# A change to a kernel

A Trainium2 kernel in Tile for eight cores. Each change is traced through the code before it is run; then its result is given, and at the end why.

## The reference

~~~python
import math
import jax, jax.numpy as jnp
from jax import lax
import numpy as np
D_MODEL = 2048
BATCH = 1
SEQ = 256
DEPTH = 2
GRID_W = 64
MIX_WIDTH = D_MODEL
DIFF_HEADS = 8
DIFF_QK_DIM = MIX_WIDTH // (4 * DIFF_HEADS)
DIFF_V_DIM = 2 * DIFF_QK_DIM
DIFF_W = DIFF_HEADS * DIFF_V_DIM
NA_HEADS = 8
NA_HEAD_DIM = MIX_WIDTH // (2 * NA_HEADS)
NA_W = NA_HEADS * NA_HEAD_DIM
NA_WIN_ROWS = 8
NA_WIN_COLS = 16
IN_COLS = 3 * DIFF_W + 3 * NA_W
D_FF = 4 * D_MODEL
ROPE_THETA = 10000.0
EPS = 1e-6
Q_BLOCK = 128
kernel_name = "hybrid_diffattn_natten_encoder"
def rmsnorm(x, g):
    xf = x.astype(jnp.float32)
    y = xf * lax.rsqrt(jnp.mean(xf * xf, axis=-1, keepdims=True) + EPS)
    return (y * g.astype(jnp.float32)).astype(x.dtype)
def rope_tables(seq, dim):
    inv_freq = 1.0 / (ROPE_THETA ** (jnp.arange(0, dim, 2, dtype=jnp.float32) / dim))
    ang = jnp.arange(seq, dtype=jnp.float32)[:, None] * inv_freq[None, :]
    return jnp.cos(ang), jnp.sin(ang)
def apply_rope(x, cos, sin):
    xf = x.astype(jnp.float32)
    x1, x2 = jnp.split(xf, 2, axis=-1)
    c = cos[None, :, None, None, :]
    s = sin[None, :, None, None, :]
    return jnp.concatenate([x1 * c - x2 * s, x2 * c + x1 * s], axis=-1).astype(x.dtype)
def diff_attention(q, k, v, lam, lambda_init, subln_g):
    b, s, h, _, d = q.shape
    nblk = s // Q_BLOCK
    scale = d ** -0.5
    qb = jnp.moveaxis(q.reshape(b, nblk, Q_BLOCK, h, 2, d), 1, 0)
    def block(qi):
        sc = jnp.einsum('bqhmd,bkhmd->bhmqk', qi, k).astype(jnp.float32) * scale
        p = jax.nn.softmax(sc, axis=-1)
        w = (p[:, :, 0] - lam * p[:, :, 1]).astype(v.dtype)
        return jnp.einsum('bhqk,bkhe->bqhe', w, v)
    o = lax.map(block, qb)
    o = jnp.moveaxis(o, 0, 1).reshape(b, s, h, DIFF_V_DIM)
    o = rmsnorm(o, subln_g) * (1.0 - lambda_init)
    return o.reshape(b, s, h * DIFF_V_DIM)
def neighbourhood_attention(q, k, v, rpb):
    b, s, h, d = q.shape
    rows = s // GRID_W
    kr = min(NA_WIN_ROWS, rows)
    kc = NA_WIN_COLS
    scale = d ** -0.5
    qg = q.reshape(b, rows, GRID_W, h, d)
    kg = k.reshape(b, rows, GRID_W, h, d)
    vg = v.reshape(b, rows, GRID_W, h, d)
    c = np.arange(GRID_W)
    cs = np.clip(c - kc // 2, 0, GRID_W - kc)
    col_idx = cs[:, None] + np.arange(kc)
    col_rel = col_idx - c[:, None] + (NA_WIN_COLS - 1)
    def row_block(r):
        rs = jnp.clip(r - kr // 2, 0, rows - kr)
        q_r = lax.dynamic_index_in_dim(qg, r, axis=1, keepdims=False)
        k_rows = lax.dynamic_slice_in_dim(kg, rs, kr, axis=1)
        v_rows = lax.dynamic_slice_in_dim(vg, rs, kr, axis=1)
        k_nb = k_rows[:, :, col_idx]
        v_nb = v_rows[:, :, col_idx]
        row_rel = rs + jnp.arange(kr) - r + (NA_WIN_ROWS - 1)
        bias = jnp.take(rpb, row_rel, axis=1)[:, :, col_rel]
        bias = jnp.transpose(bias, (0, 2, 1, 3)).astype(jnp.float32)
        sc = jnp.einsum('bchd,brcjhd->bhcrj', q_r, k_nb).astype(jnp.float32) * scale + bias[None]
        p = jax.nn.softmax(sc.reshape(b, h, GRID_W, kr * kc), axis=-1).reshape(b, h, GRID_W, kr, kc)
        return jnp.einsum('bhcrj,brcjhd->bchd', p.astype(v.dtype), v_nb)
    o = lax.map(row_block, jnp.arange(rows))
    return jnp.moveaxis(o, 0, 1).reshape(b, s, h * d)
def setup_float32(seed: int = 0) -> dict:
    key = jax.random.key(0)
    ks = jax.random.split(key, 15)
    f32 = jnp.float32
    nrm = lambda k, shape, sc: jax.random.normal(k, shape, f32) * sc
    return {
        "x": nrm(ks[0], (BATCH, SEQ, D_MODEL), 1.0),
        "attn_norm": 1.0 + nrm(ks[1], (DEPTH, D_MODEL), 0.05),
        "w_in": nrm(ks[2], (DEPTH, D_MODEL, IN_COLS), D_MODEL ** -0.5),
        "lambda_q1": nrm(ks[3], (DEPTH, DIFF_QK_DIM), 0.1),
        "lambda_k1": nrm(ks[4], (DEPTH, DIFF_QK_DIM), 0.1),
        "lambda_q2": nrm(ks[5], (DEPTH, DIFF_QK_DIM), 0.1),
        "lambda_k2": nrm(ks[6], (DEPTH, DIFF_QK_DIM), 0.1),
        "diff_subln": 1.0 + nrm(ks[7], (DEPTH, DIFF_V_DIM), 0.05),
        "na_norm": 1.0 + nrm(ks[8], (DEPTH, NA_W), 0.05),
        "na_rpb": nrm(ks[9], (DEPTH, NA_HEADS, 2 * NA_WIN_ROWS - 1, 2 * NA_WIN_COLS - 1), 0.1),
        "w_out": nrm(ks[10], (DEPTH, MIX_WIDTH, D_MODEL), MIX_WIDTH ** -0.5),
        "mlp_norm": 1.0 + nrm(ks[11], (DEPTH, D_MODEL), 0.05),
        "w_mlp_in": nrm(ks[12], (DEPTH, D_MODEL, D_FF), D_MODEL ** -0.5),
        "w_mlp_out": nrm(ks[13], (DEPTH, D_FF, D_MODEL), D_FF ** -0.5),
        "final_norm": 1.0 + nrm(ks[14], (D_MODEL,), 0.05),
    }
def reference_float32(x, attn_norm, w_in, lambda_q1, lambda_k1, lambda_q2, lambda_k2, diff_subln,
              na_norm, na_rpb, w_out, mlp_norm, w_mlp_in, w_mlp_out, final_norm):
    b, s, _ = x.shape
    cos, sin = rope_tables(s, DIFF_QK_DIM)
    split_pts = [DIFF_W, 2 * DIFF_W, 3 * DIFF_W, 3 * DIFF_W + NA_W, 3 * DIFF_W + 2 * NA_W]
    for l in range(DEPTH):
        lambda_init = 0.8 - 0.6 * math.exp(-0.3 * l)
        h = rmsnorm(x, attn_norm[l])
        proj = jnp.einsum('bsd,dc->bsc', h, w_in[l])
        qd, kd, vd, qn, kn, vn = jnp.split(proj, split_pts, axis=-1)
        qd = apply_rope(qd.reshape(b, s, DIFF_HEADS, 2, DIFF_QK_DIM), cos, sin)
        kd = apply_rope(kd.reshape(b, s, DIFF_HEADS, 2, DIFF_QK_DIM), cos, sin)
        vd = vd.reshape(b, s, DIFF_HEADS, DIFF_V_DIM)
        lam = (jnp.exp(jnp.sum(lambda_q1[l].astype(jnp.float32) * lambda_k1[l].astype(jnp.float32)))
               - jnp.exp(jnp.sum(lambda_q2[l].astype(jnp.float32) * lambda_k2[l].astype(jnp.float32)))
               + lambda_init)
        o_diff = diff_attention(qd, kd, vd, lam, lambda_init, diff_subln[l])
        o_na = neighbourhood_attention(qn.reshape(b, s, NA_HEADS, NA_HEAD_DIM),
                                       kn.reshape(b, s, NA_HEADS, NA_HEAD_DIM),
                                       vn.reshape(b, s, NA_HEADS, NA_HEAD_DIM),
                                       na_rpb[l])
        o_na = rmsnorm(o_na, na_norm[l])
        mix = jnp.concatenate([o_diff, o_na], axis=-1)
        x = x + jnp.einsum('bsc,cd->bsd', mix, w_out[l])
        h = rmsnorm(x, mlp_norm[l])
        u = jax.nn.relu(jnp.einsum('bsd,df->bsf', h, w_mlp_in[l]))
        x = x + jnp.einsum('bsf,fd->bsd', u * u, w_mlp_out[l])
    return rmsnorm(x, final_norm)
_drawn_inputs = setup_float32
def setup_float32(seed=0):
    import zlib
    import numpy as np
    out = dict(_drawn_inputs(seed))
    spreads = {}
    factors = {}
    for name, (base, spread) in spreads.items():
        noise = np.random.default_rng([zlib.crc32(name.encode()), seed]).standard_normal(out[name].shape)
        drawn = base * np.exp(spread * noise) if base else spread * noise
        out[name] = __import__('jax').numpy.asarray(drawn.astype(out[name].dtype))
    for name, factor in factors.items():
        out[name] = (out[name] * factor).astype(out[name].dtype)
    return out
def setup_inputs():
    return {k: jnp.asarray(v).astype(jnp.bfloat16) for k, v in setup_float32(0).items()}
def reference(**inputs):
    out = reference_float32(**{k: v.astype(jnp.float32) for k, v in inputs.items()})
    return jax.tree.map(lambda v: v.astype(jnp.bfloat16), out)
~~~

## The kernel

This version passes the check below. Parts that the changes do not touch are left out, as marked.

~~~python
import math
import numpy as np
import ml_dtypes
import concourse.bass as bass
from concourse import mybir
BF = mybir.dt.bfloat16
F32 = mybir.dt.float32
Act = mybir.ActivationFunctionType
Alu = mybir.AluOpType
AX = mybir.AxisListType
GROUPS = [list(range(8))]
ALL = ("core_a", "core_b", "hbm")
PAIR = ("core_a", "core_b")
EPS = 1e-6
D = 2048
def input_shard_spec():
    return {
        "w_out": (None, None, ALL),
        "w_mlp_in": (None, None, ALL),
        "w_mlp_out": (None, ALL, None),
        "mlp_norm": (None, ALL),
        "final_norm": (ALL,),
        "na_norm": (None, PAIR),
        "na_rpb": (None, PAIR, None, None),
    }
def _tables():
    bf = ml_dtypes.bfloat16
    ident = np.eye(128, dtype=np.float32)
    flip = np.zeros((128, 256), np.float32)
    for i in range(128):
        flip[i, i // 64 * 64 + 63 - i % 64] = 1.0
    perm = np.zeros((128, 128), np.float32)
    for d in range(128):
        if d % 64 < 32:
            perm[d + 32, d] = -1.0
        else:
            perm[d - 32, d] = 1.0
    sel = np.zeros((128, 256), np.float32)
    sel[:16, :128] = 1.0
    for i in range(16):
        if (i // 2) % 2 == 1:
            sel[i, 128:] = 1.0
    shared = np.concatenate([ident, flip, perm, sel], axis=1).astype(bf)
    inv_freq = 1.0 / (10000.0 ** (np.arange(0, 64, 2, dtype=np.float32) / 64))
    ang = np.arange(256, dtype=np.float32)[:, None] * inv_freq[None, :]
    cos = np.cos(ang).T[np.arange(128) % 32]
    sin = np.sin(ang).T[np.arange(128) % 32]
    c = np.arange(64)
    cs = np.clip(c - 8, 0, 48)
    win = (c[None, :] >= cs[:, None]) & (c[None, :] < cs[:, None] + 16)
    win = np.tile(win, (2, 4)).astype(np.float32)
    zero = np.zeros((128, 256), np.float32)
    one = np.ones((128, 256), np.float32)
    by_kind = np.stack(
        [
            np.concatenate([cos, sin, zero], axis=1),
            np.concatenate([one, zero, (win - 1.0) * 1e30], axis=1),
        ]
    ).astype(bf)
    small = np.zeros((2, 128, 8), np.float32)
    small[0, :64, 0] = 64 ** -0.5
    small[0, 64:, 1] = 64 ** -0.5
    small[0, :, 2] = 1.0
    small[0, :, 3] = -0.5
    small[1, :, 0:2] = 128 ** -0.5
    small[1, :, 4] = 1.0
    return shared, by_kind, small
def kernel(tc, ins, outs):
    nc = tc.nc
    shared_np, kind_np, small_np = _tables()
    shared_d = nc.inline_tensor(shared_np, name="k_shared")
    kind_d = nc.inline_tensor(kind_np, name="k_kind")
    small_d = nc.inline_tensor(small_np, name="k_small")
    out = outs[0]
    with (
        tc.sbuf_pool(name="wp", bufs=13) as wp,
        tc.sbuf_pool(name="cst", bufs=1) as cst,
        tc.sbuf_pool(name="rx", bufs=1) as rx,
        tc.sbuf_pool(name="wk", bufs=2) as wk,
        tc.psum_pool(name="ps", bufs=4) as psp,
        tc.manual_schedule(engines={mybir.EngineType.PE, mybir.EngineType.DVE, mybir.EngineType.Activation, mybir.EngineType.SP, mybir.EngineType.Pool}),
    ):
        def bank(tag, dt=F32):
            return psp.tile([128, 512 if dt == F32 else 1024], dt, name="bk" + tag, tag="bk" + tag)
        gates = {}
        def after(inst, gate):
            gates.setdefault(gate, []).append(inst)
        def sync_dep(inst, on, why):
            tc.add_manual_dep(
                inst.ins, on.ins.name,
                mybir.DependencyInfo(mybir.DependencyClass.Sync, mybir.DependencyReason.DATA),
                reason=why,
            )
        def open_gate(gate, inst):
            for g in gates.pop(gate, []):
                sync_dep(g, inst, gate)
        shr = cst.tile([128, 768], BF, name="shr")
        nc.sync.dma_start(out=shr[:, 0:128], in_=shared_d[:, 0:128])
        ident, flip, perm = shr[:, 0:128], shr[:, 128:256], shr[:, 384:512]
        sel_all, sel_na = shr[0:16, 512:640], shr[0:16, 640:768]
        vrow = cst.tile([28, 128], BF, name="vrow")
        nc.sync.dma_start(out=vrow[0:16], in_=ins["attn_norm"][0].rearrange("(k p) -> k p", p=128))
        xin = [wk.tile([128, D], BF, name=f"xin{t}", tag="big", bufs=3) for t in range(2)]
        for cc_ in range(2):
            for t in range(2):
                nc.scalar.dma_start(
                    out=xin[t][:, cc_ * 1024:cc_ * 1024 + 1024],
                    in_=ins["x"][0, t * 128:(t + 1) * 128, cc_ * 1024:cc_ * 1024 + 1024],
                )
        nc.scalar.preload_act_table_set("natural_log_exp_and_others")
        pid_sp = nc.sync.partition_id()
        pid_gp = nc.gpsimd.partition_id()
        wdma = []
        def wload(out, in_, gate=None, depth=4):
            i = nc.sync.dma_start(out=out, in_=in_)
            if len(wdma) >= depth:
                sync_dep(i, wdma[-depth], "depth")
            if gate:
                after(i, gate)
            wdma.append(i)
        def load_layer(l):
            w = {}
            w_in = ins["w_in"][l].rearrange("(k p) (s g r c) -> p k s g r c", p=128, s=2, g=3, r=4)
            s_, r_ = bass.ds(pid_sp % 2, 1), bass.ds(pid_sp // 2, 1)
            w["qk"] = []
            for ch in range(2):
                tl = wp.tile([128, 8, 2, 256], BF, name=f"wqk{l}{ch}", tag="w")
                for kk in range(8):
                    src = w_in[:, ch * 8 + kk, s_, 0:2, r_, :].rearrange("p s g r c -> p (s g r) c")
                    wload(tl[:, kk], src, depth=8)
                w["qk"].append(tl)
            tl = wp.tile([128, 16, 256], BF, name=f"wv{l}", tag="w")
            for ch in range(4):
                src = w_in[:, ch * 4:ch * 4 + 4, s_, 2, r_, :].rearrange("p k s r c -> p k (s r c)")
                wload(tl[:, ch * 4:ch * 4 + 4], src, depth=8)
            w["v"] = tl
            tl = wp.tile([128, 16, 256], BF, name=f"wout{l}", tag="w")
            src = ins["w_out"][l].rearrange("(k p) c -> p k c", p=128)
            for ch in range(4):
                wload(tl[:, ch * 4:ch * 4 + 4], src[:, ch * 4:ch * 4 + 4])
            w["out"] = tl
            w["m1"] = []
            src = ins["w_mlp_in"][l].rearrange("(k p) c -> p k c", p=128)
            for ch in range(4):
                tl = wp.tile([128, 16, 256], BF, name=f"m1{l}{ch}", tag="w")
                for kk in range(0, 16, 4):
                    wload(tl[:, kk:kk + 4], src[:, kk:kk + 4, ch * 256:ch * 256 + 256],
                          {(0, 2): "m0", (0, 3): "x0", (1, 1): "n1"}.get((l, ch)) if kk == 0 else None)
                w["m1"].append(tl)
            w["m2"] = []
            src = ins["w_mlp_out"][l].rearrange("(k p) c -> p k c", p=128)
            for ch in range(4):
                tl = wp.tile([128, 8, 512], BF, name=f"m2{l}{ch}", tag="w")
                for kk in range(0, 8, 2):
                    wload(tl[:, kk:kk + 2], src[:, kk:kk + 2, ch * 512:ch * 512 + 512],
                          f"x{l}" if l == 1 and ch == 0 and kk == 0 else None)
# ... lines 157 to 179 left out
        epst = cst.tile([128, 1], F32, name="epst")
        nc.vector.memset(epst[:], EPS)
# ... lines 182 to 209 left out
        def lambda_exp(l):
# ... lines 211 to 214 left out
            nc.vector.reduce_sum(sums[:], pr[:], axis=AX.X)
            lamex[l] = wk.tile([128, 2], F32, name="lamex")
            nc.scalar.activation(lamex[l][:], sums[:], Act.Exp)
# ... lines 218 to 235 left out
        recv, bufs_ = {}, [rn[:]]
        for t in range(2):
            recv["n", t] = rn[:, t, :, :, 0:128]
            recv["f", t] = rn[:, t]
            for nm in "mxy":
                tl = rx.tile([128, 2, 8, 128], BF, name=f"r{nm}{t}")
                recv[nm, t] = tl[:]
                bufs_.append(tl[:])
            for nm in "MXN":
                tl = rx.tile([16, 128], BF, name=f"r{nm}{t}s")
                recv[nm, t] = tl[:]
# ... lines 247 to 253 left out
        def kt(t, k):
            return recv["n", t][:, k % 2, k // 2]
        def x0(k, t=slice(None)):
            return recv["y", k // 8].rearrange("p j r c -> p (j r) c").rearrange("p (k t) c -> p k t c", t=2)[:, k % 8, t]
        KORD = list(range(0, 16, 2)) + list(range(1, 16, 2))
        with tc.collective(replica_groups=GROUPS, shared_outs=bufs_, sems=len(names)) as cc:
# ... lines 260 to 270 left out
            def load_rpb(l, gate=None):
                for h in range(2):
                    base = rpb[l, h]
                    for r in range(2):
                        src = bass.AP(base.tensor, base.offset + (5 - r) * 31 + 15 - 63, [[1, 64], [31, 6], [1, 64]])
                        i = nc.gpsimd.dma_start(out=rp[r * 64:r * 64 + 64, l, h], in_=src)
# ... lines 277 to 280 left out
            def gather(n, dst, src):
                inc = cc.remote_dma_broadcast_einops(dst, src, remote_sem=sem[n], repeat="R p f -> S p R f")
                cc.wait_inc(sem[n], inc, acquire=[dst])
            def scatter(n, dst, src):
                inc = cc.remote_dma_broadcast_einops(dst, src, remote_sem=sem[n], rearrange="R p S f -> S p R f")
                cc.wait_inc(sem[n], inc, acquire=[dst])
# ... lines 287 to 291 left out
            def row_send(n, p):
                rw = wk.tile([64, 128], BF, name="rowp", bufs=3)
# ... lines 294 to 297 left out
                dst = recv[n[0], n[2]]
                inc = cc.remote_dma_broadcast_einops(dst, rw[0:64:32], remote_sem=sem[n], repeat="R p f -> S (R p) f")
                cc.wait_inc(sem[n], inc, acquire=[dst])
            def row_get(n, count, sel, column=False):
                src = recv[n[0], n[2]]
                p = bank("b")
                nc.tensor.matmul(p[:, 0:128], sel, src, start=True, stop=True)
                if column:
                    nc.tensor.matmul(p[:, 128:129], src, sel[:, 0:1], start=True, stop=True)
                w = 129 if column else 128
                ln = wk.tile([128, 129], F32, name="lnr")
                nc.scalar.activation(ln[:, :w], p[:, :w], Act.Ln, bias=epst[:], scale=1.0 / count)
                rb = wk.tile([128, 129], F32, name="rb", bufs=4)
                nc.scalar.activation(rb[:, :w], ln[:, :w], Act.Exp, scale=-0.5)
                return rb
            def first_x(g, t, eng):
# ... lines 314 to 316 left out
                dst = recv["y", g // 2].rearrange("p j r c -> p (j r) c").rearrange("p (k t) c -> p k t c", t=2)[:, g % 2 * 4:g % 2 * 4 + 4, t]
                src = p[:, :512].rearrange("p (k c) -> p k c", k=4)
                if eng:
                    for k in range(4):
                        nc.scalar.activation(dst[:, k], src[:, k], Act.Copy, scale=gv0[:, g * 4 + k:g * 4 + k + 1])
                else:
                    gb = gv0[:, g * 4:g * 4 + 4].unsqueeze(2).to_broadcast([128, 4, 128])
                    nc.vector.tensor_tensor(dst, src, gb, op=Alu.mult)
            def first_stat(t):
                ss = wk.tile([128, 1], F32, name="ssr")
                junk = wk.tile([128, D], BF, name="junk", tag="big", bufs=3)
                nc.scalar.activation(junk[:], xin[t][:], Act.Square, accum_out=ss[:])
                ln = wk.tile([128, 1], F32, name="ln1")
                nc.scalar.activation(ln[:], ss[:], Act.Ln, bias=epst[:], scale=1.0 / D)
                rs = wk.tile([128, 1], F32, name=f"rs{t}", bufs=1)
                nc.scalar.activation(rs[:], ln[:], Act.Exp, scale=-0.5)
                return rs
            def first_diag(rs):
                dg = wk.tile([128, 128], F32, name="dg")
                nc.scalar.activation(dg[:], identf[:], Act.Copy, scale=rs[:])
# ... lines 337 to 341 left out
            def tables(t, rb):
                tb = wk.tile([128, 2, 128], BF, name=f"tb{t}", bufs=1)
# ... lines 344 to 353 left out
            def rope_mix(raw, t, i0, tb, p, dst):
                src = raw[:, i0:i0 + 2, t * 128:t * 128 + 128]
                a = wk.tile([128, 2, 128], BF, name="ropea")
                b = wk.tile([128, 2, 128], BF, name="ropeb")
                nc.vector.tensor_tensor(a[:], src, tb[:, 0].unsqueeze(1).to_broadcast([128, 2, 128]), op=Alu.mult)
                nc.vector.tensor_tensor(b[:], p[:, :256].rearrange("p (i c) -> p i c", i=2), tb[:, 1].unsqueeze(1).to_broadcast([128, 2, 128]), op=Alu.mult)
                nc.vector.tensor_add(dst, a[:], b[:])
            def new_qkv():
                raw = wk.tile([128, 4, 256], BF, name="raw", bufs=1)
                kr = wk.tile([128, 2, 256], BF, name="kr", bufs=1)
                qm = wk.tile([128, 2, 2, 256], BF, name="qm", bufs=1)
                vs = [wk.tile([128, 256], BF, name=f"v{t}", tag=f"v{t}", bufs=1) for t in range(2)]
# ... lines 366 to 368 left out
            def mix_q(q, t, tb, p):
                qq = wk.tile([128, 2, 128], BF, name="qrope")
                rope_mix(q[0], t, 2, tb, p, qq[:])
                nc.scalar.activation(q[2][:, :, 1, t * 128:t * 128 + 128], qq[:], Act.Copy, scale=sm[:, 1:2])
# ... lines 373 to 395 left out
            def v_copy(p, vs, t, rs):
                if t:
                    nc.vector.tensor_scalar_mul(vs[t][:], p[:, :256], rs)
                else:
                    nc.scalar.activation(vs[t][:], p[:, :256], Act.Copy, scale=rs)
            class Attention:
                def __init__(s, l, q):
                    s.l = l
                    s.raw, s.kr, s.qm, s.vs = q
                    s.st = {}
                def S(s, t, h):
# ... lines 407 to 412 left out
                    s.st[t, h] = {"p": p}
                def mx(s, t, h):
                    d = s.st[t, h]
                    d["nmx"] = [wk.tile([128, 1], F32, name=f"nmx{m}", bufs=4) for m in range(2)]
                    for m in range(2):
                        nc.vector.tensor_reduce(d["nmx"][m][:], d["p"][:, m * 256:m * 256 + 256], axis=AX.X, op=Alu.max, negate=True)
                def ex(s, t, h):
                    d = s.st[t, h]
                    d["sums"] = wk.tile([128, 2], F32, name="sums", bufs=4)
                    d["pr"] = wk.tile([128, 2, 256], BF, name="pr", bufs=4)
                    for m in range(2):
                        nc.scalar.activation(d["pr"][:, m], d["p"][:, m * 256:m * 256 + 256], Act.Exp, bias=d["nmx"][m][:], accum_out=d["sums"][:, m:m + 1])
                def cf(s, t, h):
                    d = s.st[t, h]
                    d["dg"] = wk.tile([128, 2, 128], BF, name="dgs")
                    cf = wk.tile([128, 2], F32, name="cf", bufs=4)
# ... lines 429 to 431 left out
                def start(s, t, h, n):
                    s.st[t, h]["pt"] = bank("b")
                    warm(s.st[t, h]["pt"], n)
                def T(s, t, h):
                    d = s.st[t, h]
# ... lines 437 to 441 left out
                def wt(s, t, h):
                    d = s.st[t, h]
                    d["wT"] = wk.tile([128, 2, 128], BF, name="wT")
                    src = d["pt"][:, :256].rearrange("p (b q) -> p b q", b=2)
                    nc.scalar.copy(d["wT"][:], src) if (t, h) == (0, 0) else nc.vector.tensor_copy(d["wT"][:], src)
                def PV(s, t, h):
                    d = s.st[t, h]
# ... lines 449 to 451 left out
                def sq(s, t, h):
                    d = s.st[t, h]
                    d["sq"] = wk.tile([128, 128], BF, name="osq", bufs=4)
                    nc.scalar.activation(d["sq"][:], d["po"][:, :128], Act.Square)
                def pb(s, t, h):
                    d = s.st[t, h]
                    d["pb"] = bank("b")
                    nc.tensor.matmul(d["pb"][:, :128], onesb[:], d["sq"][:], start=True, stop=True)
                def ln(s, t, h):
                    d = s.st[t, h]
                    ln = wk.tile([128, 128], F32, name="oln")
                    nc.scalar.activation(ln[:], d["pb"][:, :128], Act.Ln, bias=epst[:], scale=1.0 / 128)
                    d["rr"] = wk.tile([128, 128], F32, name="orr")
                    nc.scalar.activation(d["rr"][:], ln[:], Act.Exp, scale=expn)
                def ou(s, t, h):
                    d = s.st[t, h]
                    pay = wk.tile([128, 128], BF, name="pay", bufs=6)
                    i = nc.vector.scalar_tensor_tensor(out=pay[:], in0=d["po"][:, :128], scalar=geff[s.l][:, h:h + 1], in1=d["rr"][:], op0=Alu.mult, op1=Alu.mult)
                    gather(("m", s.l, t, h), recv["m", t][:, h], pay[:])
                    if (t, h) == (0, 1):
                        open_gate(f"m{s.l}", i)
                def ro(s, t):
                    s.st[t] = row_sum([s.st[t, h]["sq"][:] for h in range(2)])
                def rs(s, t):
                    row_send(("M", s.l, t), s.st[t])
# ... lines 477 to 483 left out
            class Project:
# ... lines 485 to 489 left out
                def part(s, h):
                    mix = recv["m", s.t]
# ... lines 492 to 510 left out
                def out(s, j):
# ... lines 512 to 516 left out
                    pay = wk.tile([128, 128], BF, name="pay", bufs=6)
                    i = nc.scalar.activation(pay[:], xres[s.t][:, j], Act.Copy, scale=gvec("mlp", s.l)[:, j:j + 1])
                    if (s.t, j) == (0, 1):
                        x_pay[s.l] = i
                    gather(("x", s.l, s.t, j), recv["x", s.t][:, j], pay[:])
                def squares(s):
                    s.sq = []
                    for j in range(2):
                        sq = wk.tile([128, 128], BF, name="xsq", bufs=4)
                        nc.scalar.activation(sq[:], xres[s.t][:, j], Act.Square)
                        s.sq.append(sq)
                def row(s):
                    s.rp = row_sum([q[:] for q in s.sq])
                    row_send(("X", s.l, s.t), s.rp)
            class Mlp:
                def __init__(s, l, t, w):
                    s.l, s.t, s.w = l, t, w
                    s.x = recv["x", t]
                    s.uT = wk.tile([128, 8, 128], BF, name="uT")
                    s.ypay = wk.tile([128, 2, 8, 128], BF, name="ypay", tag="big", bufs=3)
                def stat(s):
                    s.rb = row_get(("X", s.l, s.t), D, sel_all)
# ... lines 539 to 559 left out
                def act(s, b):
# ... lines 561 to 563 left out
                        in1=s.rb[:, 0:128].unsqueeze(1).to_broadcast([128, 4, 128]), op0=Alu.max, op1=Alu.mult,
                    )
                    nc.scalar.activation(s.uT[:, b * 4:b * 4 + 4], ub[:], Act.Square)
                def out_mm(s, p, where, f, start):
                    for at, size, S, j in where:
                        last = f == 7 and at == where[-1][0]
                        if s.l == 0:
                            nc.tensor.matmul(
                                p[:, at:at + 128], s.w["m2"][S // 2][:, f, (S % 2) * 256 + j * 128:(S % 2) * 256 + j * 128 + 128],
                                s.uT[:, f], start=start and at == 0, stop=last,
                            )
                        else:
                            rhs = s.w["m2"][S // 2][:, f].rearrange("p (r j c) -> p r j c", r=2, j=2)
                            nc.tensor.matmul(p[:, at:at + size], s.uT[:, f], rhs[:, :, j] if size == 256 else rhs, start=start and at == 0, stop=last)
                def out(s, banks):
                    steps, ps = [], {}
                    for half in range(2):
                        for bi, where in enumerate(banks):
                            for f in range(half * 4, half * 4 + 4):
                                def g(bi=bi, where=where, f=f):
                                    if f == 0:
                                        ps[bi] = bank("a")
                                    s.out_mm(ps[bi], where, f, f == 0)
                                steps.append(g)
                    return ps, steps
                def by_rank(s):
                    if s.l == 0:
                        return [[(i * 128, 128, 2 * ch + i // 2, i % 2) for i in range(4)] for ch in range(4)]
                    return [[(0, 512, 2 * ch, 0)] for ch in range(4)]
                def by_half(s, j):
                    sets = [(0, 4), (4, 2), (6, 2)] if j else [(0, 4), (4, 4)]
                    if s.l == 0:
                        return [[(i * 128, 128, a + i, j) for i in range(n)] for a, n in sets]
                    return [[(i * 256, 256, a + 2 * i, j) for i in range(n // 2)] for a, n in sets]
                def copy_rank(s, p, ch, act):
                    dst = s.ypay[:, :, 2 * ch:2 * ch + 2].rearrange("p j r c -> p r j c")
                    src = p[:].rearrange("p (r j c) -> p r j c", r=2, j=2)
                    nc.scalar.copy(dst, src) if act else nc.vector.tensor_copy(dst, src)
                def copy_half(s, p, a, n, j, act):
                    src = p[:, :n * 128].rearrange("p (r c) -> p r c", r=n)
                    dst = s.ypay[:, j, a:a + n]
                    nc.scalar.copy(dst, src) if act else nc.vector.tensor_copy(dst, src)
                def send(s, j):
                    scatter(("y", s.l, s.t, j), recv["y", s.t][:, j], s.ypay[:, j])
            class Reduce:
                def __init__(s, l, t):
                    s.l, s.t, s.p, s.sq = l, t, [None, None], []
                def seed(s, j):
                    s.p[j] = bank("b")
                    if s.l == 0:
                        nc.tensor.matmul(s.p[j][:, 0:128], identf[:], xres[s.t][:, j], start=True, stop=False)
                    else:
                        nc.tensor.matmul(s.p[j][:, 0:128], xres[s.t][:, j], identf[:], start=True, stop=False)
                def add(s, j):
                    y = recv["y", s.t]
                    for r in range(8):
                        nc.tensor.matmul(s.p[j][:, 0:128], ident, y[:, j, r], start=False, stop=r == 7)
                def tree(s):
                    y = recv["y", s.t]
                    a = wk.tile([128, 2, 4, 128], F32, name="ya", tag="ya", bufs=1)
                    nc.vector.tensor_tensor(a[:], y[:, :, 0:4], y[:, :, 4:8], op=Alu.add)
                    nc.vector.tensor_tensor(a[:, :, 0:2], a[:, :, 0:2], a[:, :, 2:4], op=Alu.add)
                    nc.vector.tensor_tensor(a[:, :, 0], a[:, :, 0], a[:, :, 1], op=Alu.add)
                    s.sum = wk.tile([128, 2, 128], F32, name="ysum", bufs=1)
                    if s.l == 0:
                        nc.vector.tensor_tensor(s.sum[:], a[:, :, 0], xres[s.t][:], op=Alu.add)
                    else:
                        p = bank("b")
                        for j in range(2):
                            nc.tensor.matmul(p[:, j * 128:j * 128 + 128], xres[s.t][:, j], identf[:], start=True, stop=True)
                        nc.vector.tensor_tensor(s.sum[:], a[:, :, 0], p[:, 0:256].rearrange("p (j c) -> p j c", j=2), op=Alu.add)
                def out(s, j):
                    p = s.p[j][:, 0:128] if s.p[j] else s.sum[:, j]
                    if s.l == 0:
                        pay = wk.tile([128, 128], BF, name="pay", bufs=6)
                        i = nc.scalar.activation(pay[:], p, Act.Copy, scale=gvec("attn", 1)[:, j:j + 1])
                        gather(("n", 0, s.t, j), recv["n", s.t][:, j], pay[:])
                        sq = wk.tile([128, 128], BF, name="xsq", bufs=4)
                        nc.scalar.activation(sq[:], p, Act.Square)
# ... lines 643 to 661 stand in the diff
                for i, f in enumerate(steps):
                    for g in at.get(i, []):
                        g()
                    f()
                for i in sorted(at):
# ... lines 667 to 672 stand in the diff
            q = new_qkv()
            raw, kr, qm, vs = q
            for g in range(2):
                for t in range(2):
                    first_x(g, t, t)
            acc = [bank("a") for _ in range(3)]
            rs, pb = [None, None], [None, None]
            tb = [None, None]
            hold = {}
            def k_cols(k):
                for i in range(2):
                    mm = nc.tensor.matmul(acc[i][:, :256], wslice(w, k, i), x0(k), start=k == 0, stop=k == 15)
                if k == 6:
                    open_gate("k8", mm)
            def q_cols(k):
                for i in range(2):
                    nc.tensor.matmul(acc[2][:, i * 128:i * 128 + 128], wslice(w, k, 2 + i), x0(k, 0), start=k == 0 and i == 0, stop=k == 15 and i == 1)
            load_rpb(0, "k8")
            load_late("k8")
            for k in range(16):
                if k in (2, 3, 5, 6):
                    n = (2, 3, 5, 6).index(k)
                    first_x(2 + n // 2, n % 2, n == 1)
                if k == 8:
                    for t in range(2):
                        rs[t] = first_stat(t)
                if k == 11:
                    dgs0 = [first_diag(rs[t]) for t in range(2)]
                    nc.vector.tensor_scalar_mul(flipf[:], flip, fna)
                k_cols(k)
                if k:
                    q_cols(k - 1)
            nc.scalar.copy(raw[:, 0], acc[0][:, :256])
            nc.vector.tensor_copy(raw[:, 1], acc[1][:, :256])
            q_cols(15)
            for t in range(2):
                tb[t] = tables(t, first_bcast(dgs0[t]))
            qk_copy(acc[2], raw, 0, 2)
            pv0, st0 = v_mm(w, 0, True)
            pk = [rope_perm(raw, t, 0) for t in range(2)]
            pv1, st1 = v_mm(w, 1, True)
            sv = [f for two in zip(st0, st1) for f in two]
            run(sv[:16])
            mix_k(q, 0, tb[0], pk[0])
            pq = rope_perm(raw, 0, 2)
            mix_k(q, 1, tb[1], pk[1])
            mix_q(q, 0, tb[0], pq)
            run(sv[16:24])
            def v_rest():
                run(sv[24:])
            def v_late():
                v_copy(pv0, vs, 0, rs[0][:])
                v_copy(pv1, vs, 1, rs[1][:])
            def make_late_q(w, q, tb, first):
                d = {}
                def qa():
                    d["p"], d["s"] = qk_mm(w, 1, (2, 3), first)
                    run(d["s"][:16])
                def qb():
                    run(d["s"][16:])
                def qc():
                    qk_copy(d["p"], q[0], 1, 2)
                    mix_q(q, 1, tb(), rope_perm(q[0], 1, 2))
                return qa, qb, qc
            def consts_late():
                spread_rest()
                layer_gains(0)
                init_res()
            late_q = make_late_q(w, q, lambda: tb[1], True)
            TAIL = "pb01 ro0 W0 ou00 ln01 rs0 ou01 qc Wa W1 X0 S10 mx10 ex10 S11 mx11 ex11 W2"
            ATT = (
                "S00 mx00 S01 ex00 mx01 le lv ex01 vs qa w00 cf00 T00 cf01 v1 wt00 T01 PV00 wt01 cl sq00 pb00 PV01 ln00 sq01 qb " + TAIL,
                "S00 mx00 S01 ex00 mx01 ex01 vs w00 cf00 T00 cf01 v1 wt00 T01 PV00 wt01 sq00 qa pb00 PV01 ln00 sq01 qb " + TAIL,
            )
            for l in range(2):
                w = weights[l]
                att = Attention(l, q)
                pj = [Project(l, t, w) for t in range(2)]
                ml = [Mlp(l, t, w) for t in range(2)]
                rd = [Reduce(l, t) for t in range(2)]
                first = pj[0].part(0)
                def w0():
                    pj[0].start(WARM_W)
                    run(first[:1])
                def wa():
                    run(first[1:9])
                    pj[0].stat()
                    run(first[9:])
                def w1():
                    run(pj[0].part(1))
                def x0_():
                    pj[0].out(0)
                    pj[0].out(1)
                    open_gate(f"x{l}", x_pay[l])
                    pj[0].squares()
                def w2():
                    pj[0].row()
                    ml[0].start(WARM_M)
                att.do(ATT[l], {
                    "le": (lambda: None) if l else lambda: lambda_exp(0),
                    "lv": (lambda: None) if l else lambda: layer_lambda(0),
                    "cl": (lambda: None) if l else consts_late,
                    "vs": v_rest,
                    "v1": v_late, "qa": late_q[0], "qb": late_q[1], "qc": late_q[2],
                    "W0": w0, "Wa": wa, "W1": w1, "X0": x0_, "W2": w2, "w00": lambda: att.start(0, 0, 0 if l else WARM_T),
                })
                rest = {
                    12: "cf10 T10 wt10 cf11",
                    24: "PV10 sq10 T11 wt11",
                    36: "pb10 ln10 PV11 sq11",
                    50: "pb11 ro1 ou10 ln11 rs1 ou11",
                }
                if l == 0:
                    weights.append(load_layer(1))
                at = {i: [lambda f=f: att.do(f)] for i, f in rest.items()}
                at.setdefault(40, []).append(ml[0].stat)
                run(ml[0].inn(0), at)
                ml[0].act(0)
                pj1 = [[lambda: pj[1].start(0)] + pj[1].part(0), pj[1].part(1)]
                run(ml[0].inn(1), {36: pj1[0] + [pj[1].stat], 52: pj1[1] + [lambda: pj[1].out(0), lambda: pj[1].out(1), pj[1].squares]})
                ml[0].act(1)
                banks = ml[0].by_rank()
                def out_first(half, at={}):
                    ps, steps = ml[0].out(banks[half * 2:half * 2 + 2])
                    run(steps, at)
                    for b in range(2):
                        ml[0].copy_rank(ps[b], half * 2 + b, b)
                if l == 0:
                    load_rpb(1)
                    nc.gpsimd.dma_start(out=gfin[:], in_=ins["final_norm"][:].partition_broadcast(128))
                out_first(0, {12: [pj[1].row]})
                ml[1].start(0)
                run(ml[1].inn(0), {56: [ml[1].stat]})
                ml[1].act(0)
                run(ml[1].inn(1), {8: [lambda: lambda_exp(1), lambda: layer_lambda(1), lambda: layer_gains(1)]} if l == 0 else {})
                ml[1].act(1)
                out_first(1)
                for j in range(2):
                    ml[0].send(j)
                def sum_first():
                    rd[0].tree()
                    for j in range(2):
                        rd[0].out(j)
                ps, steps = ml[1].out(ml[1].by_half(0))
                run(steps)
                for b in range(2):
                    ml[1].copy_half(ps[b], b * 4, 4, 0, b == 0)
                ml[1].send(0)
                n0 = {}
                def next_tables():
                    n0["rb"] = row_get(("N", 0, 0), D, sel_all, column=True)
                    n0["tb"] = tables(0, n0["rb"])
                ps, steps = ml[1].out(ml[1].by_half(1))
                sum_first()
                rd[1].seed(0)
                rd[1].seed(1)
                run(steps[:16])
                ml[1].copy_half(ps[0], 0, 4, 1, True)
                rd[1].add(0)
                rd[1].out(0)
# ... lines 833 to 839 stand in the diff
                if l == 0:
                    w = weights[1]
                    q = new_qkv()
                    raw, kr, qm, vs = q
                    n1 = {}
                    def next_tables1():
                        n1["rb"] = row_get(("N", 0, 1), D, sel_all, column=True)
                        n1["tb"] = tables(1, n1["rb"])
                    pk0, steps = qk_mm(w, 0, (0, 1))
                    run(steps)
                    qk_copy(pk0, raw, 0, 0)
                    pk1, k1 = qk_mm(w, 1, (0, 1), halves=True)
                    run(k1[:10])
                    rd[1].add(1)
                    rd[1].out(1)
                    run(k1[10:16], {2: [next_tables]})
                    pq0, steps = qk_mm(w, 0, (2, 3))
                    run(steps[:6])
                    pk = rope_perm(raw, 0, 0)
                    mix_k(q, 0, n0["tb"], pk)
                    run(steps[6:12])
                    rd[1].row()
                    run(steps[12:])
                    qk_copy(pq0, raw, 0, 2)
                    run(k1[16:24])
                    pq = rope_perm(raw, 0, 2)
                    mix_q(q, 0, n0["tb"], pq)
                    run(k1[24:], {2: [next_tables1]})
                    qk_copy(pk1, raw, 1, 0)
                    pv0, st0 = v_mm(w, 0)
                    pv1, st1 = v_mm(w, 1)
                    run(st0[:4])
                    pk = rope_perm(raw, 1, 0)
                    mix_k(q, 1, n1["tb"], pk)
                    run(st0[4:10])
                    def v_rest(st0=st0, st1=st1):
                        run(st0[10:])
                        run(st1[:8])
                    def v_late(pv0=pv0, pv1=pv1, st1=st1, vs=vs):
                        run(st1[8:])
                        v_copy(pv0, vs, 0, n0["rb"][:, 128:129])
# ... lines 881 to 903 stand in the diff
~~~

## The check

Each version is built for the chip and then run in the instruction-level simulator with its race detector on. The run must end, and the outputs must be finite and agree with the reference within bounds. A version can fail by a data race, a semaphore race, a deadlock, NaN or inf, wrong values, a read of memory that it has not written, or a refusal by the build. The simulator fills memory that was never written with NaN and refuses most reads of bytes that still belong to an earlier tile. Tile gives a tile its slot at its first write; tiles of one tag take their slots in the order in which the code first writes them, while other ready work may be reordered; a deadlock over slots is found when the kernel is built.

## Change 1, to the kernel above

~~~diff
--- before.py
+++ after.py
@@ -643,19 +643,11 @@
                         s.sq.append(sq)
                         nc.vector.tensor_copy(xres[s.t][:, j], p)
                     else:
-                        n = 128 + 2 * j
-                        pay = wk.tile([128, n], BF, name=f"payf{j}")
+                        pay = wk.tile([128, 130], BF, name="payf")
                         nc.vector.tensor_tensor(pay[:, 0:128], p, gfin[:, j * 128:j * 128 + 128], op=Alu.mult)
-                        if j == 0:
-                            s.ss = wk.tile([128, 2], F32, name="fss")
                         sq = wk.tile([128, 128], BF, name="xsq", bufs=4)
-                        nc.scalar.activation(sq[:], p, Act.Square, accum_out=s.ss[:, j:j + 1])
-                        if j == 1:
-                            st = wk.tile([128, 1], F32, name="fst")
-                            nc.vector.tensor_add(st[:], s.ss[:, 0:1], s.ss[:, 1:2])
-                            nc.vector.tensor_copy(pay[:, 128:129], st[:])
-                            nc.vector.tensor_sub(pay[:, 129:130], st[:], pay[:, 128:129])
-                        gather(("n", 1, s.t, j), recv["f", s.t][:, j, :, 0:n], pay[:])
+                        nc.scalar.activation(sq[:], p, Act.Square, accum_out=pay[:, 128:130].bitcast(F32))
+                        gather(("n", 1, s.t, j), recv["f", s.t][:, j], pay[:])
                 def row(s):
                     row_send(("N", 0, s.t), row_sum([q[:] for q in s.sq]))
             def run(steps, at={}):
@@ -667,6 +659,26 @@
                     if i >= len(steps):
                         for g in at[i]:
                             g()
+            def final(t):
+                rv = recv["f", t]
+                ss = wk.tile([128, 1], F32, name="ssr")
+                nc.vector.reduce_sum(ss[:], rv.rearrange("p j r c -> p (j r) c")[:, :, 128:130].bitcast(F32), axis=AX.XY)
+                ln = wk.tile([128, 1], F32, name="ln1")
+                nc.scalar.activation(ln[:], ss[:], Act.Ln, bias=epst[:], scale=1.0 / D)
+                rf = wk.tile([128, 1], F32, name="rsf")
+                nc.scalar.activation(rf[:], ln[:], Act.Exp, scale=-0.5)
+                ot = wk.tile([128, 8, 256], BF, name="ot", tag="big", bufs=3)
+                src = rv[:, :, :, 0:128].rearrange("p j r c -> p r j c")
+                dst = ot[:].rearrange("p r (j c) -> p r j c", j=2)
+                for q_, a, n in ((nc.sync, 0, 3), (nc.scalar, 6, 2), (nc.sync, 3, 3)):
+                    if q_ is nc.scalar:
+                        nc.scalar.activation(dst[:, a:a + n], src[:, a:a + n], Act.Copy, scale=rf[:])
+                    else:
+                        nc.vector.tensor_scalar_mul(dst[:, a:a + n], src[:, a:a + n], rf[:])
+                    q_.dma_start(
+                        out=out[0, t * 128:(t + 1) * 128, a * 256:(a + n) * 256],
+                        in_=ot[:, a:a + n].rearrange("p r c -> p (r c)"),
+                    )
             w = weights[0]
             warm(bank("a"), 38)
             spread_first()
@@ -833,7 +845,7 @@
                 run(steps[16:20])
                 ml[1].copy_half(ps[1], 4, 2, 1, False)
                 run(steps[20:])
-                ml[1].copy_half(ps[2], 6, 2, 1, False)
+                ml[1].copy_half(ps[2], 6, 2, 1, True)
                 ml[1].send(1)
                 if l == 0:
                     rd[0].row()
@@ -881,23 +893,7 @@
                         v_copy(pv1, vs, 1, n1["rb"][:, 128:129])
                     late_q = make_late_q(w, q, lambda: n1["tb"], False)
                 else:
+                    final(0)
                     rd[1].add(1)
                     rd[1].out(1)
-            for t in range(2):
-                rv = recv["f", t]
-                ss = wk.tile([128, 1], F32, name="ssr")
-                nc.vector.reduce_sum(ss[:], rv[:, 1, :, 128:130], axis=AX.XY)
-                ln = wk.tile([128, 1], F32, name="ln1")
-                nc.scalar.activation(ln[:], ss[:], Act.Ln, bias=epst[:], scale=1.0 / D)
-                rf = wk.tile([128, 1], F32, name="rsf")
-                nc.scalar.activation(rf[:], ln[:], Act.Exp, scale=-0.5)
-                ot = wk.tile([128, 8, 256], BF, name="ot", tag="big", bufs=3)
-                src = rv[:, :, :, 0:128].rearrange("p j r c -> p r j c")
-                dst = ot[:].rearrange("p r (j c) -> p r j c", j=2)
-                nc.vector.tensor_scalar_mul(dst[:, 0:4], src[:, 0:4], rf[:])
-                nc.scalar.activation(dst[:, 4:8], src[:, 4:8], Act.Copy, scale=rf[:])
-                for c in range(2):
-                    nc.sync.dma_start(
-                        out=out[0, t * 128:(t + 1) * 128, c * 1024:c * 1024 + 1024],
-                        in_=ot[:, c * 4:c * 4 + 4].rearrange("p r c -> p (r c)"),
-                    )
+                    final(1)
~~~

### Trace

1. The diff, in order.
 - `Reduce.out`, l=1: tags `payf0`/`payf1` become one tag `payf` of [128,130] BF. `fss` and `fst` go, along with the high/low split. `accum_out` now targets `pay[:, 128:130].bitcast(F32)`. The gather destination becomes all of `recv["f", s.t][:, j]`.
 - New `final(t)`: a reduce over 16 F32 words, three pieces of `ot` (tag `big`), and DMAs on the SP and ACT queues.
 - `copy_half(ps[2], 6, 2, 1, ...)` moves from DVE to ACT, in both layers.
 - The tail loop goes; `final(0)` runs before `rd[1].add(1)`, and `final(1)` after `rd[1].out(1)`.

2. Does the gather's shape agree? Before, `n = 128 + 2 * j` gave 128 and 130 columns of `recv["f", t]`. The allocation of `rn` is left out, but the passing code needs at least 130 columns. A width of exactly 130 makes `[:, j]` [128,8,130], matching the [128,130] payload repeated over R. The printed lines fit 130 and show nothing wider.

3. Is the accumulator operand legal? `pay[:, 128:130]` starts at byte 256 of the row, a multiple of 4, and holds one fp32 word. The SBUF page of the Trainium skill asks only that the start be a multiple of the element size. The destination is fp32, so there is no low-precision accumulation. `first_stat` accumulates into an uncleared `ss`, so the accumulator overwrites. Bytes 0–255 come from DVE `tensor_tensor` and bytes 256–259 from ACT Square; all 260 are written before the gather.

4. Is the reading view legal? A row is 260 bytes, so the F32 step is 65 words. The t offset is 2·8·130·2 = 4160 bytes and the j offset 2080, both multiples of 4. The start at byte 256 is aligned as well. `"p j r c -> p (j r) c"` merges because the j step, 8·130, is eight r steps. The reduce input is [128,16,1] F32 with an fp32 output. Its sum covers 2 halves times 8 cores, 2048 columns, and `scale=1.0 / D` matches.

5. Do the two `payf` slots deadlock? First writes come in the order t0j0, t0j1, t1j0, t1j1. The third, in `rd[1].out(0)`, needs the t0j0 send to have finished reading its source. That send is issued in `sum_first` and precedes the waiter. The fourth needs t0j1, also sent in `sum_first`. The tag `pay` with six slots already recycles sources behind gathers in this way. No cycle forms.

6. Can `final(0)` hang across cores? On DVE it waits for ("n",1,0,0) and ("n",1,0,1) from eight cores. Every core issues both in `sum_first`, before its own `final(0)`. The ACT and DVE work of `rd[1].out(1)` now stands behind it, but nothing in t=0 depends on that work. `acquire=[dst]` of both halves covers the read of words 128:130 and of columns 0:128.

7. Is anything overwritten early? t=1 payloads land in `rn[:, 1]` and `final(0)` reads `rn[:, 0]`. Columns 128:130 of j=0 are new destinations, and layer 0 uses only `0:128` through `recv["n", t]`. No earlier reader of those bytes is printed: the old final read only `rv[:, 1, :, 128:130]`.

8. `big` has three slots. Before `ot` come the two `ypay` of layer 0 and then the two of layer 1. The first `ot` takes the slot of layer 0's second `ypay`, whose scatters ended long before. The second takes that of layer 1's first, scattered before `sum_first`. In `final` the pieces are r 0–2, 6–7 and 3–5, i.e. output columns 0–767, 1536–2047 and 768–1535: all 2048, once each. Should `q_ is nc.scalar` be false, DVE does the work and the values are the same.

9. The ACT `copy_half`: `scalar.copy` from PSUM fp32 to SBUF BF is legal. On ACT it follows `rd[1].out(0)`, which waits for the j=0 scatter of t=1. Every core sent that at `ml[1].send(0)`, earlier. DVE's ps[1] copy had the same predecessor. The bank is read by one engine only, so no new collision arises.

10. What does the payload contain when taken as BF? The gather reads `pay[:]` as BF and writes BF into `rn`. The two trailing elements are now raw halves of an fp32 word, where the old code stored two genuine BF numbers, `copy(st)` and `st - copy`. The high half is a finite BF near the sum. The low half is sixteen mantissa bits, and it decodes as inf or NaN when bits 14–7 are all ones. For a sum of 128 fp32 squares those bits are close to uniform, so the odds are about 1 in 256. Each core sends 2·2·128 = 512 words, so about two decode as non-finite per core and about sixteen over eight cores.

11. Does that matter to arithmetic? No: `final` reads columns 128:130 only through the F32 view, and the products read `0:128`. A plain move preserves the bits, so the output would be right. But the check refuses NaN or inf on the way as well as in an output, and the payload moves under a BF dtype. Whether a DMA's elements are examined by dtype is not printed, and the Trainium skill does not say. If they are, the first gather ("n",1,0,0) meets such an element with high probability, and some gather nearly certainly does.

12. Weighing. Shapes, alignment, slots, ordering and output coverage close on printed lines. The one thing left open is fp32 bits travelling as BF elements. About sixteen of them read as NaN or inf where the removed lines kept both halves finite. The forecast leans to a non-finite value seen during the layer 1 gather, with a pass nearly as likely if moves are treated as bytes. For a pass, the riskiest access is the F32 view in `reduce_sum`, closed by `acquire=[dst]` over both halves.

Verdict before the run: it produces NaN or inf (chance of passing: 48 in 100).

### Result

The version produced NaN or inf.

~~~text
concourse.bass_interp.WorkerFailure: Worker process crashed during simulation: 1 (exit code 1), 6 (exit code 1)
Worker 1 raised bass_rust.NonfiniteError: payf_2580 has 1 nan elements, 0.006009615384615385%
(The other workers' errors are in this exception's `raised`, and on stderr.)
~~~

## Trying a fix

Step 10 found it: worker 1's `payf_2580` has 1 NaN among 128·130 = 16640 BF elements, the printed 0.0060096 per cent. `accum_out` puts raw fp32 bits there. The payload must carry finite BF numbers, so each half sends high part and remainder.

~~~diff
--- before.py
+++ after.py
@@ -647,5 +647,8 @@
                         nc.vector.tensor_tensor(pay[:, 0:128], p, gfin[:, j * 128:j * 128 + 128], op=Alu.mult)
                         sq = wk.tile([128, 128], BF, name="xsq", bufs=4)
-                        nc.scalar.activation(sq[:], p, Act.Square, accum_out=pay[:, 128:130].bitcast(F32))
+                        st = wk.tile([128, 1], F32, name="fst")
+                        nc.scalar.activation(sq[:], p, Act.Square, accum_out=st[:])
+                        nc.vector.tensor_copy(pay[:, 128:129], st[:])
+                        nc.vector.tensor_sub(pay[:, 129:130], st[:], pay[:, 128:129])
                         gather(("n", 1, s.t, j), recv["f", s.t][:, j], pay[:])
                 def row(s):
@@ -663,5 +666,5 @@
                 rv = recv["f", t]
                 ss = wk.tile([128, 1], F32, name="ssr")
-                nc.vector.reduce_sum(ss[:], rv.rearrange("p j r c -> p (j r) c")[:, :, 128:130].bitcast(F32), axis=AX.XY)
+                nc.vector.reduce_sum(ss[:], rv.rearrange("p j r c -> p (j r) c")[:, :, 128:130], axis=AX.XY)
                 ln = wk.tile([128, 1], F32, name="ln1")
                 nc.scalar.activation(ln[:], ss[:], Act.Ln, bias=epst[:], scale=1.0 / D)
~~~

Columns 128 and 129 now hold a rounded sum and its remainder, both finite in BF, and the reduce adds 16·2 of them into fp32. The tag `fst` adds two slots of 4 bytes per partition before padding; its readers are local DVE instructions, so no cycle forms. The remaining risk is an ordering fault in `final(0)` or the moved copy, hidden by the early stop; it looks small. Chance of passing: 86 in 100.

The patched version passed the check.

The pass confirms that a finite BF pair in columns 128 and 129 satisfies the check (not run on a chip). The patch only quiets the check: the fp32 bits that it replaces were read back only as fp32, so no wrong value was there to cure. It gives up sending the fp32 sum itself: the copy and the subtraction, which stood only in the j=1 half before change 1, now run in each half, and the rounded remainder drops low bits of the sum. "Must carry finite BF numbers" holds only for this check and a BF move. The printed code shows no second place.

## Why change 1 failed

The rule comes from the message: a non-finite element that an instruction takes under a float dtype can stop the run. The message does not name the instruction. In the printed code only the gather takes columns 128:130 of `payf` as BF, so it is the likely one; the patch changed the accumulator's write as well, so the pass does not separate the two. The removed lines were protected by sending `copy(st)` and `st - copy`.

There was no numeric fault, as `final` read the columns only through `.bitcast(F32)`. Only the simulator's check objects. On a chip the sum should arrive bit for bit (not run): source and destination have one dtype, and the DMA page of the Trainium skill speaks of a cast when they differ.

The trace in hindsight. The forecast before the run was right. Step 10 decided it, by asking what the raw halves of an fp32 word are as BF. Its numbers recount: 2·2·128 = 512 words per core, at 1 in 256 about two per core and sixteen over eight.

Step 2 rested on the left-out allocation of `rn`, and the 4160-byte offset in step 4 rests on it too. Step 12 therefore said too much when it wrote that shapes and alignment close on printed lines. Step 11 left open whether moved elements are examined by dtype. The result shows that `payf` was examined as BF, without naming the instruction. The patched version keeps the one `payf` tag, `final` and the ACT copy, and its pass bears out steps 5 to 9. It drops the F32 view, so it does not test steps 3 and 4 on that view.

To carry over. When fp32 bits are packed into a BF tile, check every view that takes them as BF, a move included, because the low half can decode as NaN or inf and this simulator can stop on it. A rounded BF part plus a BF remainder stays finite for a finite sum in BF range, at the cost of some low bits.
